# A change to a kernel

A Trainium2 kernel in Tile for eight cores. Each change is traced through the code before it is run; then its result is given, and at the end why.

## The inputs

From the reference program:

~~~python
D_MODEL = 1024
BATCH = 1
SEQ = 256
DEPTH = 2
CHUNK = 64
N_A = DEPTH // 2
N_B = DEPTH - N_A
N_DENSE = (DEPTH + 1) // 2
N_MOE = DEPTH // 2
GMLP_CHUNK = 128
A_FFN = 6 * D_MODEL
A_HALF = A_FFN // 2
A_GROUPS = 8
A_GROUP_DIM = A_HALF // A_GROUPS
B_HEAD_DIM = 64
B_HEADS = D_MODEL // B_HEAD_DIM
Q_BLOCK = 128
D_FF = ((8 * D_MODEL // 3 + 255) // 256) * 256
N_EXPERTS = 8
TOP_K = 2
D_EXPERT = 7 * D_MODEL // 2
RMS_EPS = 1e-6
NEG_INF = -1e30
kernel_name = "yoco_gmlp_fox_moe_trunk"
_drawn_inputs = setup_float32
def setup_float32(seed: int = 0) -> dict:
    key = jax.random.key(0)
    ks = jax.random.split(key, 24)
    def dense(k, shape, fan_in, s=1.0):
        return jax.random.normal(k, shape, jnp.float32) * (s * fan_in ** -0.5)
    def gain(k, shape):
        return 1.0 + 0.02 * jax.random.normal(k, shape, jnp.float32)
    return {
        "x": jax.random.normal(ks[0], (BATCH, SEQ, D_MODEL), jnp.float32),
        "a_norm_g": gain(ks[1], (N_A, D_MODEL)),
        "a_w_in": dense(ks[2], (N_A, D_MODEL, A_FFN), D_MODEL),
        "a_v_norm_g": gain(ks[3], (N_A, A_HALF)),
        "a_w_spatial": dense(ks[4], (N_A, A_GROUPS, GMLP_CHUNK, GMLP_CHUNK), GMLP_CHUNK, 0.5),
        "a_b_spatial": 1.0 + 0.1 * jax.random.normal(ks[5], (N_A, A_GROUPS, GMLP_CHUNK), jnp.float32),
        "a_w_out": dense(ks[6], (N_A, A_HALF, D_MODEL), A_HALF),
        "f_norm_g": gain(ks[7], (N_DENSE, D_MODEL)),
        "f_w_in": dense(ks[8], (N_DENSE, D_MODEL, 2 * D_FF), D_MODEL),
        "f_w_out": dense(ks[9], (N_DENSE, D_FF, D_MODEL), D_FF),
        "kv_norm_g": gain(ks[10], (D_MODEL,)),
        "kv_w": dense(ks[11], (D_MODEL, 2 * D_MODEL + B_HEADS), D_MODEL),
        "kv_b_f": 4.0 + 0.1 * jax.random.normal(ks[12], (B_HEADS,), jnp.float32),
        "k_norm_g": gain(ks[13], (B_HEAD_DIM,)),
        "b_norm_g": gain(ks[14], (N_B, D_MODEL)),
        "b_w_in": dense(ks[15], (N_B, D_MODEL, 2 * D_MODEL), D_MODEL),
        "q_norm_g": gain(ks[16], (N_B, B_HEAD_DIM)),
        "b_w_out": dense(ks[17], (N_B, D_MODEL, D_MODEL), D_MODEL),
        "m_norm_g": gain(ks[18], (N_MOE, D_MODEL)),
        "m_w_router": dense(ks[19], (N_MOE, D_MODEL, N_EXPERTS), D_MODEL),
        "m_w_in": dense(ks[20], (N_MOE, N_EXPERTS, D_MODEL, 2 * D_EXPERT), D_MODEL),
        "m_w_out": dense(ks[21], (N_MOE, N_EXPERTS, D_EXPERT, D_MODEL), D_EXPERT),
    }
def setup_float32(seed=0):
    import zlib
    import numpy as np
    out = dict(_drawn_inputs(seed))
    spreads = {}
    factors = {'a_v_norm_g': 3.438,
     'kv_norm_g': 8.0,
     'kv_b_f': 3.807,
     'k_norm_g': 5.066,
     'b_norm_g': 4.507,
     'q_norm_g': 8.0,
     'm_norm_g': 2.68}
    for name, (base, spread) in spreads.items():
        noise = np.random.default_rng([zlib.crc32(name.encode()), seed]).standard_normal(out[name].shape)
        drawn = base * np.exp(spread * noise) if base else spread * noise
        out[name] = __import__('jax').numpy.asarray(drawn.astype(out[name].dtype))
    for name, factor in factors.items():
        out[name] = (out[name] * factor).astype(out[name].dtype)
    return out
def setup_inputs():
    return {k: jnp.asarray(v).astype(jnp.bfloat16) for k, v in setup_float32(0).items()}
~~~

## The kernel

This version passes the check below. Parts that the changes do not touch are left out, as marked.

~~~python
import numpy as np
import concourse.bass as bass
from concourse import mybir
F32 = mybir.dt.float32
BF = mybir.dt.bfloat16
F16 = mybir.dt.float16
AF = mybir.ActivationFunctionType
OP = mybir.AluOpType
AX = mybir.AxisListType
GROUPS = [list(range(8))]
EPS = 1e-6
NEG = -1e30
CAP = 96
def input_shard_spec():
    e = ("core_a", "core_b", "hbm")
    return {
        "a_v_norm_g": (None, e),
        "a_w_spatial": (None, e, None, None),
        "a_b_spatial": (None, e, None),
        "a_w_out": (None, e, None),
        "f_norm_g": (None, e),
        "f_w_out": (None, e, None),
# ... lines 23 to 29 left out
def kernel(tc, ins, outs):
    nc = tc.nc
    V, S, G, PE, SP = nc.vector, nc.scalar, nc.gpsimd, nc.tensor, nc.sync
# ... lines 33 to 36 left out
    psum = es.enter_context(tc.psum_pool(name="psum", bufs=1))
    P0 = es.enter_context(tc.sbuf_pool(name="p0", bufs=1))
    PW = es.enter_context(tc.sbuf_pool(name="pw", bufs=1))
    def mm_ps(shape, dt=F32, tag="mm", bufs=4):
        return psum.tile(shape, dt, name="ps_" + tag, tag=tag, bufs=bufs)
    loads = []
    def load(dst, src, depth=3, q=None):
        i = (q or SP).dma_start(out=dst, in_=src)
        if depth is None:
            return i
        loads.append(i)
        if len(loads) > depth:
            tc.add_manual_dep(
                i.ins, loads[-1 - depth].ins.name,
                mybir.DependencyInfo(mybir.DependencyClass.Sync, mybir.DependencyReason.DATA),
                reason="bound the loads in flight",
            )
        return i
    def after(inst, anchor):
        tc.add_manual_dep(
            inst.ins, anchor.ins.name,
            mybir.DependencyInfo(mybir.DependencyClass.NoSync, mybir.DependencyReason.SCHED_ONLY),
            reason="order on the engine",
        )
        return inst
    ea = ExitStack()
    PK = ea.enter_context(tc.sbuf_pool(name="pk", bufs=1))
    eb = ExitStack()
    PA = eb.enter_context(tc.sbuf_pool(name="pa", bufs=1))
    S.preload_act_table_set("gelu_and_others")
    xtok = PA.tile([128, 2, 1024], BF, name="xtok", tag="snd1")
    x2 = ins["x"][0].rearrange("(c p) d -> p c d", p=128)
    wvs = [PW.tile([128, 4, 384], BF, name="wv%d" % i, tag="wi%s6" % "ab"[i]) for i in range(2)]
    wus = [PW.tile([128, 4, 384], BF, name="wu%d" % i, tag="wi%s7" % "ab"[i]) for i in range(2)]
    win = ins["a_w_in"][0].rearrange("(k p) n -> p k n", p=128)
    small = PA.tile([128, 8], BF, name="ga_bf")
    wsp = PA.tile([128, 128], BF, name="wsp")
    bsp = PA.tile([128, 128], BF, name="bsp")
    gvb = PA.tile([128, 3], BF, name="gvb")
    awo01 = PW.tile([128, 2, 1024], BF, name="awo01", tag="wod0")
    awo2 = PA.tile([128, 1, 1024], BF, name="awo2")
    awo = [awo01[:, 0, :], awo01[:, 1, :], awo2[:, 0, :]]
    awo_s = ins["a_w_out"][0].rearrange("(k p) n -> p k n", p=128)
    xown = PA.tile([128, 2, 128], BF, name="xown")
    gfb = PA.tile([128, 1], BF, name="gfb")
    gkv = PK.tile([128, 2, 8], BF, name="gkv")
    bfb = PK.tile([128, 2], BF, name="bfb")
    gkq = PK.tile([128, 2], BF, name="gkq")
    gmb = PK.tile([128, 1], BF, name="gmb")
    wrb = PK.tile([128, 8], BF, name="wrb")
    sel = P0.tile([128, 8], F32, name="sel")
# ... lines 88 to 99 left out
    for k in range(3):
        load(awo[k], awo_s[:, k, :])
    load(gfb[:], ins["f_norm_g"][0].unsqueeze(1), None)
    load(gkv[:, 0, :], ins["kv_norm_g"][:].rearrange("(k p) -> p k", p=128), None)
    load(gkv[:, 1, :], ins["b_norm_g"][0].rearrange("(k p) -> p k", p=128), None)
    kvraw = PA.tile([128, 8, 514], BF, name="kvraw")
# ... lines 106 to 112 left out
    fwi = PA.tile([128, 8, 704], BF, name="fwi")
# ... lines 114 to 122 left out
    fwo_t = PA.tile([128, 3, 1024], BF, name="fwo")
    fwo = [fwo_t[:, k, :] for k in range(3)]
    KF = [(0, 128), (128, 128), (256, 96)]
    for k, (o, n) in enumerate(KF):
        load(fwo_t[:n, k, :], ins["f_w_out"][0, o:o + n, :])
    load(gmb[:], ins["m_norm_g"][0].unsqueeze(1), None)
    load(wrb[:], ins["m_w_router"][0], None)
    load(sel[:], eye8[bass.ds(pid, 1), :].flatten().partition_broadcast(128), None)
    wo = PK.tile([128, 8, 128], BF, name="wo", tag="wo")
    load(wo[:], ins["b_w_out"][0].rearrange("(k p) n -> p k n", p=128))
    NJ = 14
    wia = [None] * NJ
    wib = [None] * NJ
    mwi = ins["m_w_in"][0, 0].rearrange("(k p) n -> p k n", p=128)
    mwo = ins["m_w_out"][0, 0].rearrange("(k p) n -> p k n", p=128)
    wod = [None] * NJ
    def load_in(j, pool):
        wia[j] = pool.tile([128, 8, 256], BF, name="wia%d" % j, tag="wia%d" % j)
        wib[j] = pool.tile([128, 8, 256], BF, name="wib%d" % j, tag="wib%d" % j)
        for k in (0, 4):
            load(wia[j][:, k:k + 4, :], mwi[:, k:k + 4, j * 256:j * 256 + 256])
            load(wib[j][:, k:k + 4, :], mwi[:, k:k + 4, 3584 + j * 256:3584 + j * 256 + 256])
    def load_out(j, pool, tag=None):
        wod[j] = pool.tile([128, 2, 1024], BF, name="wod%d" % j, tag=tag or "wod%d" % j)
        for k in range(2):
            load(wod[j][:, k, :], mwo[:, 2 * j + k, :])
    NE, NO1 = 8, 1
    for j in range(6):
        load_in(j, PW)
    E = mybir.EngineType
    es.enter_context(tc.manual_schedule(engines={E.PE, E.Activation, E.DVE, E.Pool}))
    nsel = P0.tile([2, 2, 128], F16, name="nsel")
    mh = P0.tile([128, 4], F32, name="mh")
    G.memset(mh[:], -0.5)
    idf = P0.tile([128, 128], F32, name="idf")
# ... lines 158 to 161 left out
    idb = P0.tile([128, 128], BF, name="idb")
    V.tensor_copy(idb[:], idf[:])
    idh = P0.tile([128, 128], F16, name="idh")
    V.tensor_copy(idh[:], idf[:])
    ones = P0.tile([128, 128], F32, name="ones")
    G.memset(ones[:], 1.0)
    tri = P0.tile([128, 128], F32, name="tri")
    G.memset(tri[:], 1.0)
    G.affine_select(out=tri[:], in_=tri[:], compare_op=OP.is_ge, fill=0.0, base=0, pattern=[[1, 128]], channel_multiplier=-1)
    stri = P0.tile([128, 128], F32, name="stri")
    G.memset(stri[:], 1.0)
    G.affine_select(out=stri[:], in_=stri[:], compare_op=OP.is_gt, fill=0.0, base=0, pattern=[[1, 128]], channel_multiplier=-1)
    cmask = P0.tile([128, 128], F32, name="cmask")
    G.memset(cmask[:], 0.0)
    G.affine_select(out=cmask[:], in_=cmask[:], compare_op=OP.is_ge, fill=NEG, base=0, pattern=[[-1, 128]], channel_multiplier=1)
    cmb = P0.tile([128, 128], BF, name="cmb")
    V.tensor_copy(cmb[:], cmask[:])
    iot = P0.tile([128, CAP], F32, name="iot")
    G.iota(iot[:], pattern=[[1, CAP]], base=0, channel_multiplier=0, allow_small_or_imprecise_dtypes=True)
    ga = PA.tile([128, 8], F32, name="ga")
    V.tensor_copy(ga[:], small[:])
    gv = PA.tile([128, 3], F32, name="gv")
    gf = PA.tile([128, 1], F32, name="gf")
    bB = PA.tile([128, 128], F32, name="bB")
    def rstd_of(ss, n, pool, nm):
        r = pool.tile([128, 1], F32, name=nm)
        V.tensor_scalar(r[:], ss, 1.0 / n, EPS, op0=OP.mult, op1=OP.add)
        G.tensor_tensor(r[:], r[:], mh[:, 0:1], op=OP.pow)
        return r
    def bcast_row(r, pool, nm):
        diag = pool.tile([128, 128], F32, name=nm + "_d", tag="diag")
        V.tensor_scalar(diag[:], idf[:], r[:], None, op0=OP.mult)
        ps = mm_ps([128, 128], tag="sm", bufs=2)
        PE.matmul(ps[:], lhsT=ones[:], rhs=diag[:], start=True, stop=True)
        R = pool.tile([128, 128], F32, name=nm, tag="R" + nm[-1])
        S.activation(R[:], ps[:], AF.Copy)
        return R
    class Block:
        def __init__(self, stream, outs):
            self.cm = tc.collective(replica_groups=GROUPS, shared_outs=outs, sems=len(outs), stream=stream)
            self.cc, self.outs, self.open = self.cm.__enter__(), outs, True
        def send(self, i, src, kind, pat):
            inc = self.cc.remote_dma_broadcast_einops(self.outs[i], src, remote_sem=self.cc.sems[i], **{kind: pat})
            self.cc.wait_inc(self.cc.sems[i], inc, acquire=[self.outs[i]])
            if self.open:
                self.cm.__exit__(None, None, None)
                self.open = False
    AG = "R p f -> S p R f"
    A2A = "R p S f -> S p R f"
    wT = PA.tile([128, 128], BF, name="wT")
    xhi = PK.tile([128, 8, 256], F16, name="xhi", tag="big0")
    xlo = PK.tile([128, 8, 256], F16, name="xlo", tag="big1")
    resid = PA.tile([128, 2, 128], F32, name="res0")
    rx = [None, None]
    def x_norm(c):
        scr = PA.tile([128, 1024], F32, name="scr", tag="snd0")
        ssx = PA.tile([128, 1], F32, name="ssx%d" % c)
        S.activation(scr[:], xtok[:, c, :], AF.Square, accum_out=ssx[:])
        rx[c] = rstd_of(ssx[:], 1024, PA, "rx%d" % c)
    def x_tr(c, q):
        sl = slice(c * 128, c * 128 + 128)
        pst = mm_ps([128, 4, 128], BF, tag="sm" if c else "tp", bufs=2)
        for i in range(4):
            k = q * 4 + i
            PE.transpose(pst[:, i, :], xtok[:, c, k * 128:k * 128 + 128], idb[:])
        for i in range(4):
            k = q * 4 + i
            S.activation(xhi[:, k, sl], pst[:, i, :], AF.Copy, scale=ga[:, k:k + 1])
        for i in range(4):
            k = q * 4 + i
            V.scalar_tensor_tensor(xlo[:, k, sl], pst[:, i, :], ga[:, k:k + 1], xhi[:, k, sl], op0=OP.mult, op1=OP.subtract)
    def own_and_w():
        pst = mm_ps([128, 3, 128], BF, tag="tp", bufs=2)
        PE.transpose(pst[:, 2, :], wsp[:], idb[:])
        for c in range(2):
            PE.transpose(pst[:, c, :], xown[:, c, :], idb[:])
        V.tensor_copy(resid[:], pst[:, 0:2, :])
        V.tensor_copy(wT[:], pst[:, 2, :])
        V.memset(wT[64:128, 0:64], 0.0)
    ssa = [PA.tile([128, 8, 1], F32, name="ssa%d" % c) for c in range(2)]
    vg, uu, pv, Rx = [None] * 2, [None] * 2, [None] * 2, [None] * 2
    def v_mm(c, ks):
        sl = slice(c * 128, c * 128 + 128)
        if ks[0] == 0:
            pv[c] = mm_ps([128, 384])
        for k in ks:
            PE.matmul(pv[c][:], lhsT=xhi[:, k, sl], rhs=wvs[k // 4][:, k % 4, :], start=(k == 0), stop=False)
            PE.matmul(pv[c][:], lhsT=xlo[:, k, sl], rhs=wvs[k // 4][:, k % 4, :], start=False, stop=(k == 7))
    def v_act(c):
        vg[c] = PA.tile([128, 384], F32, name="vg%d" % c, tag="vg%d" % c)
        S.activation(vg[c][:], pv[c][:], AF.Gelu, scale=rx[c][:])
        scr = PA.tile([128, 384], F32, name="scr2", tag="snd1")
        ssv = PA.tile([128, 1], F32, name="ssv%d" % c)
        V.scalar_tensor_tensor(scr[:], vg[c][:], 1.0, vg[c][:], op0=OP.mult, op1=OP.mult, accum_out=ssv[:])
        b1.send(c, ssv[:], "repeat", AG)
    def u_part(c, ms):
        sl = slice(c * 128, c * 128 + 128)
        if uu[c] is None:
            uu[c] = PA.tile([128, 3, 128], F32, name="uu%d" % c, tag="uu%d" % c)
        for m in ms:
            ps = mm_ps([128, 128])
            for k in range(8):
                PE.matmul(ps[:], lhsT=wus[k // 4][:, k % 4, m * 128:m * 128 + 128], rhs=xhi[:, k, sl], start=(k == 0), stop=False)
                PE.matmul(ps[:], lhsT=wus[k // 4][:, k % 4, m * 128:m * 128 + 128], rhs=xlo[:, k, sl], start=False, stop=(k == 7))
            up = PA.tile([128, 128], F32, name="up", tag="up", bufs=2)
            V.tensor_tensor(up[:], ps[:], Rx[c][:], op=OP.mult)
            S.activation(uu[c][:, m, :], up[:], AF.Gelu)
    snd = [None, None]
    rcv = [PA.tile([128, 8, 128], F32, name="rcv%d" % c) for c in range(2)]
    hTf = [PA.tile([128, 8, 129], F32, name="fT%d" % c) for c in range(2)]
    b1 = Block("b1", [ssa[0][:], ssa[1][:], rcv[0][:], rcv[1][:], hTf[0][:], hTf[1][:]])
    def out_partial(c, whi, wlo, wmat, kts, hook=None):
        n = len(kts)
        snd[c] = PA.tile([128, 8, 128], F32, name="snd%d" % c, tag="snd%d" % c)
        pss = [mm_ps([128, 2, 128]) for _ in range(4)]
        for ks in (range(n - 1), range(n - 1, n)):
            for hh in range(4):
                if hook is not None and ks[0] == n - 1 and hh in hook:
                    hook[hh]()
                for i in range(2):
                    d = hh * 2 + i
                    for k in ks:
                        kn = kts[k][1]
                        w = wmat[k][:kn, d * 128:d * 128 + 128]
                        PE.matmul(pss[hh][:, i, :], lhsT=w, rhs=whi[:kn, k, :], start=(k == 0 and i == 0), stop=False)
                        PE.matmul(pss[hh][:, i, :], lhsT=w, rhs=wlo[:kn, k, :], start=False, stop=(k == n - 1 and i == 1))
                if ks[0] == n - 1:
                    S.copy(snd[c][:, hh * 2:hh * 2 + 2, :], pss[hh][:])
    rv = [None, None]
    def v_norm(c, ssa):
        ssum = PA.tile([128, 1], F32, name="ssum%d" % c)
        V.tensor_reduce(ssum[:], ssa[:, :, 0], axis=AX.X, op=OP.add)
        rv[c] = rstd_of(ssum[:], 3072, PA, "rv%d" % c)
    def mid_v(c):
        vhi = PA.tile([128, 3, 128], F16, name="vhi%d" % c)
        vlo = PA.tile([128, 3, 128], F16, name="vlo%d" % c)
        ps = mm_ps([128, 3, 128])
        for m in range(3):
            vm = vg[c][:, m * 128:m * 128 + 128]
            S.activation(vhi[:, m, :], vm, AF.Copy, scale=rv[c][:])
            V.scalar_tensor_tensor(vlo[:, m, :], vm, rv[c][:], vhi[:, m, :], op0=OP.mult, op1=OP.subtract)
            PE.matmul(ps[:, m, :], lhsT=vhi[:, m, :], rhs=wT[:], start=True, stop=False)
            PE.matmul(ps[:, m, :], lhsT=vlo[:, m, :], rhs=wT[:], start=False, stop=True)
        return ps
    def mid_t(c, ps):
        thi = PA.tile([128, 3, 128], F16, name="thi%d" % c, tag="thi%d" % c)
        tlo = PA.tile([128, 3, 128], F16, name="tlo%d" % c, tag="tlo%d" % c)
        t2s = []
        for m in range(3):
            tt = PA.tile([128, 128], F32, name="tt", tag="tt", bufs=2)
            V.scalar_tensor_tensor(tt[:], ps[:, m, :], gv[:, m:m + 1], bB[:], op0=OP.mult, op1=OP.add)
            t2 = PA.tile([128, 128], F32, name="t2", tag="t2", bufs=3)
            V.tensor_tensor(t2[:], tt[:], uu[c][:, m, :], op=OP.mult)
            S.activation(thi[:, m, :], t2[:], AF.Copy)
            t2s.append(t2)
            if m:
                V.tensor_tensor(tlo[:, m - 1, :], t2s[m - 1][:], thi[:, m - 1, :], op=OP.subtract)
        V.tensor_tensor(tlo[:, 2, :], t2s[2][:], thi[:, 2, :], op=OP.subtract)
        return thi, tlo
    h = [[resid[:, c, :] for c in range(2)]]
    def send_partial(c, stage):
        blk, i = stage
        blk.send(i + c, snd[c][:], "rearrange", A2A)
    def reduce_scatter(c, nm, pool, lvl):
        red = PA.tile([128, 128], F32, name="red%d" % c)
        V.tensor_reduce(red[:], rcv[c][:].rearrange("p r t -> p t r"), axis=AX.X, op=OP.add)
        hn = pool.tile([128, 128], F32, name=nm + "%d" % c)
        V.tensor_tensor(hn[:], red[:], h[lvl][c], op=OP.add)
        if len(h) == lvl + 1:
            h.append([None, None])
        h[lvl + 1][c] = hn[:]
        return hn
    def share_a(c, hn, g, nm, pool):
        payf = pool.tile([128, 129], F32, name=nm + "p%d" % c)
        pay = payf[:].bitcast(F16)
        sq = pool.tile([128, 128], F32, name=nm + "q%d" % c)
        S.activation(sq[:], hn[:], AF.Square)
        if g is None:
            V.tensor_copy(pay[:, 0:128], hn[:])
            V.tensor_tensor(pay[:, 128:256], hn[:], pay[:, 0:128], op=OP.subtract)
        else:
            V.tensor_scalar(pay[:, 0:128], hn[:], g[:], None, op0=OP.mult)
            V.scalar_tensor_tensor(pay[:, 128:256], hn[:], g[:], pay[:, 0:128], op0=OP.mult, op1=OP.subtract)
        return payf, sq
    def share_b(c, payf, sq, nm, stage):
        ps = mm_ps([128, 1], tag="sm", bufs=2)
        PE.matmul(ps[:], lhsT=sq[:], rhs=ones[:, 0:1], start=True, stop=True)
        S.copy(payf[:, 128:129], ps[:])
        blk, i, dst = stage
        blk.send(i + c, payf[:], "repeat", AG)
        return dst[c][:].bitcast(F16), dst[c]
    def mean_sq(hT, pool, nm):
        ms = pool.tile([128, 1], F32, name=nm)
        V.tensor_reduce(ms[:], hT[:, :, 128], axis=AX.X, op=OP.add)
        return ms
    gkvf = PK.tile([128, 2, 8], F32, name="gkvf")
    gq = PK.tile([128, 1], F32, name="gq")
    gkqf = PK.tile([128, 2], F32, name="gkqf")
    bff = PK.tile([128, 2], F32, name="bff")
    gm = PK.tile([128, 1], F32, name="gm")
    wr = PK.tile([128, 8], F32, name="wr")
    w1 = PK.tile([128, 8, 514], F16, name="w1", tag="w1")
    w2 = PK.tile([128, 8, 258], F16, name="w2", tag="w2")
    def small_gains():
        V.tensor_copy(gkqf[:], gkq[:])
        V.scalar_tensor_tensor(gq[:], gkqf[:, 0:1], 0.125, gkqf[:, 1:2], op0=OP.mult, op1=OP.mult)
        V.tensor_copy(bff[:], bfb[:])
        V.tensor_copy(gm[:], gmb[:])
        V.tensor_copy(wr[:], wrb[:])
    def fold(ks):
        for k in ks:
            S.activation(w1[:, k, 0:258], kvraw[:, k, 0:258], AF.Copy, scale=gkvf[:, 0, k:k + 1])
            V.tensor_scalar(w1[:, k, 258:514], kvraw[:, k, 258:514], gkvf[:, 1, k:k + 1], None, op0=OP.mult)
            V.scalar_tensor_tensor(w2[:, k, 130:258], kvraw[:, k, 258:386], gkvf[:, 1, k:k + 1], w1[:, k, 258:386], op0=OP.mult, op1=OP.subtract)
            V.scalar_tensor_tensor(w2[:, k, 0:130], kvraw[:, k, 0:130], gkvf[:, 0, k:k + 1], w1[:, k, 0:130], op0=OP.mult, op1=OP.subtract)
    MF = [(0, 128), (128, 128), (256, 96)]
    fps = [[None] * 3, [None] * 3]
    Rf = [None, None]
    fhi, flo = [None, None], [None, None]
    rf = [None, None]
    def f_norm_a(c):
        rf[c] = rstd_of(mean_sq(hs[c], PA, "msf%d" % c)[:], 1024, PA, "rf%d" % c)
    def f_norm_b(c):
        Rf[c] = bcast_row(rf[c], PA, "Rf%d" % c)
    def f_mm(c, m, ys=(0, 1)):
        o, n = MF[m]
        if ys[0] == 0:
            fps[c][m] = mm_ps([128, 2, 128])
        for y in ys:
            for k in range(8):
                for z in range(2):
                    PE.matmul(fps[c][m][:n, y, :], lhsT=fwi[:, k, y * 352 + o:y * 352 + o + n], rhs=hT[c][:, k, z * 128:z * 128 + 128], start=(k == 0 and z == 0), stop=(k == 7 and z == 1))
    def f_gate(c, m, filler=None):
        o, n = MF[m]
        if m == 0:
            fhi[c] = PA.tile([128, 3, 128], F16, name="fhi%d" % c, tag="thi%d" % c)
            flo[c] = PA.tile([128, 3, 128], F16, name="flo%d" % c, tag="tlo%d" % c)
        ab = PA.tile([128, 2, 128], F32, name="fab", tag="vg%d" % (m % 2))
        V.tensor_tensor(ab[:n], fps[c][m][:n], Rf[c][:n].unsqueeze(1).to_broadcast([n, 2, 128]), op=OP.mult)
        sut = PA.tile([128, 3, 128], F32, name="sut", tag="uu%d" % (m % 2))
        s, u, t = sut[:, 0, :], sut[:, 1, :], sut[:, 2, :]
        S.activation(s[:n], ab[:n, 0, :], AF.Tanh, scale=0.5)
        V.scalar_tensor_tensor(u[:n], ab[:n, 0, :], 0.5, ab[:n, 1, :], op0=OP.mult, op1=OP.mult)
        V.scalar_tensor_tensor(t[:n], s[:n], 1.0, u[:n], op0=OP.add, op1=OP.mult)
        S.activation(fhi[c][:n, m, :], t[:n], AF.Copy)
        if filler is not None:
            filler()
        V.tensor_tensor(flo[c][:n, m, :], t[:n], fhi[c][:n, m, :], op=OP.subtract)
    KA = [(0, 128), (128, 128), (256, 128)]
    hT, hT2, hs, hs2 = [[None, None] for _ in range(4)]
    warm_n = [0]
    def warm(n):
        ps = mm_ps([128, 4, 128], tag="sm", bufs=2)
        for _ in range(n):
            PE.matmul(ps[:], lhsT=idb[:], rhs=idb[:].unsqueeze(1).to_broadcast([128, 4, 128]), start=True, stop=True)
    def finish_a(c, nm, pool, lvl, g, key):
        hn = reduce_scatter(c, nm, pool, lvl)
        return share_a(c, hn, g, key, pool)
    sh, pm = [None, None], [None, None]
    kTf, b2 = [], []
    def open_b2():
        kTf.extend(PK.tile([128, 8, 129], F32, name="kT%d" % c, tag="big%d" % c) for c in range(2))
        b2.append(Block("b2", [rcv[0][:], rcv[1][:], kTf[0][:], kTf[1][:]]))
    def set_pm(c):
        pm[c] = mid_v(c)
    def set_sh(c, *a):
        sh[c] = finish_a(c, *a)
    def set_hT(c):
        hT[c], hs[c] = share_b(c, sh[c][0], sh[c][1], "f", (b1, 4, hTf))
    def set_hT2(c):
        hT2[c], hs2[c] = share_b(c, sh[c][0], sh[c][1], "k", (b2[0], 2, kTf))
    x_tr(0, 0)
    x_norm(0)
    x_tr(0, 1)
    x_tr(1, 0)
    x_tr(1, 1)
    x_norm(1)
    v_mm(0, range(0, 8))
    v_mm(1, range(0, 8))
    Rx[0] = bcast_row(rx[0], PA, "Rx0")
    Rx[1] = bcast_row(rx[1], PA, "Rx1")
    v_act(0)
    u_part(0, [0])
    v_act(1)
    own_and_w()
    V.tensor_copy(gv[:], gvb[:])
    V.tensor_copy(bB[:], bsp[:])
    u_part(0, [1])
    u_part(0, [2])
    v_norm(0, ssa[0])
    set_pm(0)
    mt0 = mid_t(0, pm[0])
    u_part(1, [0])
    u_part(1, [1])
    v_norm(1, ssa[1])
    V.tensor_copy(gkvf[:], gkv[:])
    V.tensor_copy(gf[:], gfb[:])
    u_part(1, [2])
    out_partial(0, mt0[0], mt0[1], awo, KA, {1: lambda: set_pm(1)})
    send_partial(0, (b1, 2))
    mt1 = mid_t(1, pm[1])
    fold([0])
    out_partial(1, mt1[0], mt1[1], awo, KA, {0: lambda: set_sh(0, "h1", PA, 0, gf, "f"), 3: lambda: set_hT(0)})
    send_partial(1, (b1, 2))
    load_in(6, PW)
    load_in(7, PW)
    load_out(0, PW)
    warm(6)
    f_mm(0, 0)
    f_norm_a(0)
    set_sh(1, "h1", PA, 0, gf, "f")
    f_norm_b(0)
    f_mm(0, 1, (0,))
    set_hT(1)
    f_mm(0, 1, (1,))
    open_b2()
    f_gate(0, 0, lambda: fold([1]))
    small_gains()
    f_mm(0, 2)
    f_gate(0, 1, lambda: fold([2]))
    f_norm_a(1)
    fold([3])
    f_mm(1, 0)
    f_gate(0, 2)
    f_norm_b(1)
    out_partial(0, fhi[0], flo[0], fwo, KF)
    send_partial(0, (b2[0], 0))
    f_gate(1, 0, lambda: fold([4]))
    fold([5])
    f_mm(1, 1)
    f_mm(1, 2)
    f_gate(1, 1, lambda: fold([6]))
    f_gate(1, 2)
    S.preload_act_table_set("natural_log_exp_and_others")
    out_partial(1, fhi[1], flo[1], fwo, KF, {0: lambda: set_sh(0, "h2", PK, 1, None, "k"), 3: lambda: set_hT2(0)})
    send_partial(1, (b2[0], 0))
    fold([7])
    set_sh(1, "h2", PK, 1, None, "k")
    eb.close()
    el = ExitStack()
    PD = el.enter_context(tc.sbuf_pool(name="pd", bufs=1, reuse_waits="tile"))
    for j in range(NE, NJ):
        load_in(j, PD)
    NO = 8
    for j in range(NO1, NO):
        load_out(j, PD)
    kT = PK.tile([128, 256], F32, name="kT")
    qT = PK.tile([128, 256], F32, name="qT")
    cumh = PK.tile([2, 256], F16, name="cumh")
    cuml = PK.tile([2, 256], F16, name="cuml")
# ... lines 512 to 514 left out
    oT = [PK.tile([128, 8, 128], F16, name="oT%d" % c) for c in range(2)]
    xtf = [PK.tile([128, 8, 73], F32, name="xt%d" % c) for c in range(2)]
    xt = [t[:].bitcast(F16) for t in xtf]
    def b_r(c):
        msq = mean_sq(hs2[c], PK, "msq%d" % c)
        V.tensor_scalar(msq[:], msq[:], 1.0 / 1024, EPS, op0=OP.mult, op1=OP.add)
        r = PK.tile([128, 1], F32, name="rk%d" % c)
        G.tensor_tensor(r[:], msq[:], mh[:, 0:1], op=OP.pow)
        em = PK.tile([128, 1], F32, name="em%d" % c)
        V.tensor_scalar(em[:], msq[:], EPS, None, op0=OP.mult)
        nr = PK.tile([128, 1], F32, name="nr%d" % c)
        V.tensor_scalar(nr[:], r[:], -1.0, None, op0=OP.mult)
        st[c].update(r=r, em=em, nr=nr)
    def b_proj(c, hooks):
# ... lines 529 to 532 left out
        for k in range(8):
            if k in hooks:
                hooks[k]()
            hi, lo = hh[:, k, 0:128], hh[:, k, 128:256]
            PE.matmul(p1[:], lhsT=hi, rhs=w1[:, k, 0:258], start=(k == 0), stop=False)
            PE.matmul(p1[:, 0:130], lhsT=hi, rhs=w2[:, k, 0:130], start=False, stop=False)
            PE.matmul(p1[:, 0:130], lhsT=lo, rhs=w1[:, k, 0:130], start=False, stop=(k == 7))
        if 8 in hooks:
            hooks[8]()
        for k in range(8):
            hi, lo = hh[:, k, 0:128], hh[:, k, 128:256]
            PE.matmul(p2[:], lhsT=hi, rhs=w1[:, k, 258:514], start=(k == 0), stop=False)
            PE.matmul(p2[:, 0:128], lhsT=hi, rhs=w2[:, k, 130:258], start=False, stop=False)
            PE.matmul(p2[:, 0:128], lhsT=lo, rhs=w1[:, k, 258:386], start=False, stop=(k == 7))
    def b_norm(c):
        T0 = slice(c * 128, c * 128 + 128)
        p1, p2, r = st[c]["p1"], st[c]["p2"], st[c]["r"]
        ss = PK.tile([128, 4], F32, name="ss4", tag="ss4")
        scr = PK.tile([128, 4, 64], F32, name="scr", tag="scr3")
        f = PK.tile([128, 2], F32, name="fg", tag="fg")
        V.scalar_tensor_tensor(f[:], p1[:, 128:130], r[:], bff[:], op0=OP.mult, op1=OP.add)
        fa = PK.tile([128, 2], F32, name="fga", tag="fga")
# ... lines 555 to 559 left out
        xx = PK.tile([128, 4], F32, name="xx", tag="xx")
        V.tensor_scalar(xx[:], ss[:], 1.0 / 64, st[c]["em"][:], op0=OP.mult, op1=OP.add)
        y = PK.tile([128, 4], F32, name="y", tag="y")
# ... lines 563 to 566 left out
        t = PK.tile([128, 4], F32, name="t", tag="t")
# ... lines 568 to 571 left out
        for j, p in enumerate((p1, p2)):
            a = PK.tile([128, 128], F32, name="a%d" % j, tag="a%d" % j)
            V.tensor_tensor(a[:].rearrange("p (h d) -> p h d", h=2), p[:, 0:128].rearrange("p (h d) -> p h d", h=2), y[:, 2 * j:2 * j + 2].unsqueeze(2).to_broadcast([128, 2, 64]), op=OP.mult)
            st[c]["a"].append(a)
        nlf[c] = PK.tile([128, 2], F32, name="nlf%d" % c)
        V.scalar_tensor_tensor(nlf[c][:], f[:], 0.0, fa[:], op0=OP.min, op1=OP.subtract)
    def b_tr(c):
        T0 = slice(c * 128, c * 128 + 128)
        for a, dst in zip(st[c]["a"], (kT, qT)):
            pt = mm_ps([128, 128], tag="tp", bufs=2)
            PE.transpose(pt[:], a[:], idf[:])
            if dst is kT:
                S.copy(dst[:, T0], pt[:])
            else:
                V.tensor_scalar(dst[:, T0], pt[:], gq[:], None, op0=OP.mult)
        pc = mm_ps([2, 128], tag="sm", bufs=2)
        PE.matmul(pc[:], lhsT=nlf[c][:], rhs=tri[:], start=True, stop=(c == 0))
        if c == 1:
            PE.matmul(pc[:], lhsT=nlf[0][:], rhs=ones[:], start=False, stop=True)
        V.tensor_copy(cumh[:, T0], pc[:])
        V.tensor_tensor(cuml[:, T0], pc[:], cumh[:, T0], op=OP.subtract)
    def b_gate(c):
        vv[c] = PK.tile([128, 128], F16, name="vv%d" % c)
        S.activation(vv[c][:], st[c]["p1"][:, 130:258], AF.Copy, scale=st[c]["r"][:])
        sg = PK.tile([128, 128], F32, name="sg", tag="sg", bufs=2)
        S.activation(sg[:], st[c]["p2"][:, 128:256], AF.Exp, scale=st[c]["nr"][:])
        V.tensor_scalar(sg[:], sg[:], 1.0, None, op0=OP.add)
        V.reciprocal(sg[:], sg[:])
        st[c]["sg"] = sg
    def b_qk(c):
        T0 = slice(c * 128, c * 128 + 128)
        nk = (c + 1) * 128
        pls = [mm_ps([128, 256]) for i in range(2)]
        for i in range(2):
            PE.matmul(pls[i][:, 0:nk], lhsT=qT[i * 64:i * 64 + 64, T0], rhs=kT[i * 64:i * 64 + 64, 0:nk], start=True, stop=False)
            PE.matmul(pls[i][:, c * 128:nk], lhsT=idb[:], rhs=cmb[:], start=False, stop=False)
            PE.matmul(pls[i][:, 0:nk], lhsT=nsel[:, i, :], rhs=cumh[:, 0:nk], start=False, stop=False)
            PE.matmul(pls[i][:, 0:nk], lhsT=nsel[:, i, :], rhs=cuml[:, 0:nk], start=False, stop=True)
        st[c]["pls"] = pls
    def b_soft(c):
        nk, pls = (c + 1) * 128, st[c]["pls"]
        nm = PK.tile([128, 2], F32, name="nm", tag="nm")
        for i in range(2):
            V.tensor_reduce(nm[:, i:i + 1], pls[i][:, 0:nk], axis=AX.X, op=OP.max, negate=True)
        pr = PK.tile([128, 2, 256], F16, name="pr", tag="pr", bufs=2)
        sm = PK.tile([128, 2], F32, name="sm", tag="smx", bufs=2)
        for i in range(2):
            S.activation(pr[:, i, 0:nk], pls[i][:, 0:nk], AF.Exp, bias=nm[:, i:i + 1], accum_out=sm[:, i:i + 1])
        V.reciprocal(sm[:], sm[:])
        st[c].update(pr=pr, sm=sm)
    def b_pv(c):
        pr, sm, sg = st[c]["pr"], st[c]["sm"], st[c]["sg"]
        pT = PK.tile([128, 4, 128], F16, name="pT", tag="pT")
        pt = mm_ps([128, 4, 128], F16, tag="tp", bufs=2)
        po = mm_ps([128, 128], tag="sm", bufs=2)
        og = PK.tile([128, 128], F16, name="og", tag="og")
        for i in range(2):
            for b in range(c + 1):
                PE.transpose(pt[:, i * 2 + b, :], pr[:, i, b * 128:b * 128 + 128], idh[:])
            (S.copy if i else V.tensor_copy)(pT[:, i * 2:i * 2 + c + 1, :], pt[:, i * 2:i * 2 + c + 1, :])
        for i in range(2):
            for b in range(c + 1):
                PE.matmul(po[:, i * 64:i * 64 + 64], lhsT=pT[:, i * 2 + b, :], rhs=vv[b][:, i * 64:i * 64 + 64], start=(b == 0), stop=(b == c))
        for i in range(2):
            V.scalar_tensor_tensor(og[:, i * 64:i * 64 + 64], po[:, i * 64:i * 64 + 64], sm[:, i:i + 1], sg[:, i * 64:i * 64 + 64], op0=OP.mult, op1=OP.mult)
        pt = mm_ps([128, 128], F16, tag="tp", bufs=2)
        PE.transpose(pt[:], og[:], idh[:])
        pay = PK.tile([128, 128], F16, name="opay%d" % c)
        V.tensor_copy(pay[:], pt[:])
        b3[0].send(c, pay[:], "repeat", AG)
    h3t = P0.tile([128, 2, 128], F32, name="h3t")
    def B_out(c):
        ps = mm_ps([128, 128], tag="mm")
        for k in range(8):
            PE.matmul(ps[:], lhsT=wo[:, k, :], rhs=oT[c][:, k, :], start=(k == 0), stop=(k == 7))
        h3 = PK.tile([128, 128], F32, name="h3_%d" % c)
        V.tensor_tensor(h3[:], ps[:], h[2][c], op=OP.add)
        xg = PK.tile([128, 128], F32, name="xg%d" % c)
        S.activation(xg[:], h3[:], AF.Copy, scale=gm[:])
        sq = PK.tile([128, 128], F32, name="sq%d" % c)
        V.tensor_tensor(sq[:], h3[:], h3[:], op=OP.mult)
        pr = mm_ps([128, 16], tag="sm", bufs=2)
        PE.matmul(pr[:, 0:8], lhsT=xg[:], rhs=wr[:], start=True, stop=True)
        PE.matmul(pr[:, 8:9], lhsT=sq[:], rhs=ones[:, 0:1], start=True, stop=True)
        xpf = PK.tile([128, 73], F32, name="xp%d" % c)
        xp = xpf[:].bitcast(F16)
        V.tensor_copy(xpf[:, 64:73], pr[:, 0:9])
        pt = mm_ps([128, 128], tag="tp", bufs=2)
        PE.transpose(pt[:], xg[:], idf[:])
        S.copy(xp[:, 0:128], pt[:])
        b3[0].send(2 + c, xpf[:], "repeat", AG)
        pt = mm_ps([128, 128], tag="tp", bufs=2)
        PE.transpose(pt[:], h3[:], idf[:])
        V.tensor_copy(h3t[:, c, :], pt[:])
    def tr_qk(c):
        b_tr(c)
        b_qk(c)
    b_r(0)
    b_proj(0, {5: lambda: set_hT2(1)})
    b3.append(Block("b3", [oT[0][:], oT[1][:], xtf[0][:], xtf[1][:]]))
    b_norm(0)
    b_gate(0)
    b_r(1)
    b_proj(1, {8: lambda: tr_qk(0)})
    b_soft(0)
    b_norm(1)
    warm(6)
    b_tr(1)
    b_gate(1)
# ... lines 681 to 685 left out
    B_out(0)
    warm(6)
    B_out(1)
    warm(8)
    msk = P0.tile([128, 2, 8], F32, name="msk")
    gat = P0.tile([128, 2, 8], F32, name="gat")
    r3 = [None, None]
    for c in range(2):
        lg9 = PK.tile([128, 9], F32, name="lg9_%d" % c)
        V.tensor_reduce(lg9[:], xtf[c][:, :, 64:73].rearrange("p r e -> p e r"), axis=AX.X, op=OP.add)
        r3[c] = rstd_of(lg9[:, 8:9], 1024, P0, "r3_%d" % c)
        top = PK.tile([128, 8], F32, name="top%d" % c)
        V.max(top[:], lg9[:, 0:8])
        V.tensor_scalar(msk[:, c, :], lg9[:, 0:8], top[:, 1:2], None, op0=OP.is_ge)
        mid = PK.tile([128, 1], F32, name="mid%d" % c)
        V.tensor_tensor(mid[:], top[:, 0:1], top[:, 1:2], op=OP.add)
        dd = PK.tile([128, 8], F32, name="dd%d" % c)
# ... lines 703 to 706 left out
        V.tensor_tensor(gat[:, c, :], dd[:], msk[:, c, :], op=OP.mult)
    pp = mm_ps([128, 2, 8], tag="sm", bufs=2)
    PE.matmul(pp[:, 0, :], lhsT=stri[:], rhs=msk[:, 0, :], start=True, stop=True)
    PE.matmul(pp[:, 1, :], lhsT=stri[:], rhs=msk[:, 1, :], start=True, stop=False)
    PE.matmul(pp[:, 1, :], lhsT=ones[:], rhs=msk[:, 0, :], start=False, stop=True)
    pos = P0.tile([128, 2, 8], F32, name="pos")
    V.tensor_copy(pos[:], pp[:])
    px, own = [None, None], [None, None]
    for c in range(2):
        own[c] = own_p = P0.tile([128, 2], F32, name="ownp%d" % c)
        scr = PK.tile([128, 8], F32, name="scr4", tag="scr4")
        V.scalar_tensor_tensor(scr[:], pos[:, c, :], 1.0, sel[:], op0=OP.mult, op1=OP.mult, accum_out=own_p[:, 0:1])
        V.scalar_tensor_tensor(scr[:], msk[:, c, :], r3[c][:], sel[:], op0=OP.mult, op1=OP.mult, accum_out=own_p[:, 1:2])
        px[c] = P0.tile([128, CAP], F16, name="px%d" % c)
        V.tensor_scalar(px[c][:], iot[:], own_p[:, 0:1], own_p[:, 1:2], op0=OP.is_equal, op1=OP.mult)
    pc = mm_ps([128, 8], tag="sm", bufs=2)
    for c in range(2):
        PE.matmul(pc[:], lhsT=ones[:], rhs=msk[:, c, :], start=(c == 0), stop=(c == 1))
    cntf = P0.tile([1, 1], F32, name="cntf")
    V.tensor_reduce(cntf[:], pc[0:1, :], axis=AX.X, op=OP.max)
    cnt = P0.tile([1, 1], mybir.dt.int32, name="cnt")
    V.tensor_copy(cnt[:], cntf[:])
    xs = P0.tile([128, 8, CAP], BF, name="xs")
    for hh in range(2):
        ps = mm_ps([128, 4, CAP])
        for i in range(4):
            d = hh * 4 + i
            for c in range(2):
                PE.matmul(ps[:, i, :], lhsT=xt[c][:, d, 0:128], rhs=px[c][:], start=(c == 0), stop=(c == 1))
        (S.copy if hh else V.tensor_copy)(xs[:, hh * 4:hh * 4 + 4, :], ps[:])
    pgT = P0.tile([CAP, 8, 2, 128], F16, name="pgT")
    pgs = {}
    def combine_rows(e):
        pgs[e] = P0.tile([128, 2, CAP], F16, name="pg", tag="pg", bufs=2)
        for c in range(2):
            V.tensor_scalar(pgs[e][:, c, :], iot[:], pos[:, c, e:e + 1], gat[:, c, e:e + 1], op0=OP.is_equal, op1=OP.mult)
    def combine_matrix(e):
        pt = mm_ps([CAP, 2, 128], F16, tag="tp", bufs=2)
        for c in range(2):
            PE.transpose(pt[:, c, :], pgs[e][:, c, :], idh[:])
        S.copy(pgT[:, e, :, :], pt[:])
    py = [mm_ps([CAP, 512], tag="mm"), mm_ps([CAP, 512], tag="mm")]
    LATE = {8: (0, "wia0"), 9: (0, "wib0"), 10: (1, "wia1"), 11: (1, "wib1"), 12: (2, "wia2"), 13: (2, "wib2")}
    def up(j, e):
        ps = mm_ps([128, 2, CAP], tag="mm")
        for z, w in enumerate((wia[j], wib[j])):
            for k in range(8):
                PE.matmul(ps[:, z, :], lhsT=w[:, k, e * 128:e * 128 + 128], rhs=xs[:, k, :], start=(k == 0), stop=(k == 7))
        sl = P0.tile([128, CAP], F32, name="sl", tag="sl", bufs=2)
        S.activation(sl[:], ps[:, 0, :], AF.Silu)
        tb = P0.tile([128, CAP], BF, name="tb", tag="tb", bufs=3)
        V.tensor_tensor(tb[:], sl[:], ps[:, 1, :], op=OP.mult)
        return tb
    def down(j, e, tb):
        for n in range(2):
            PE.matmul(py[n][:], lhsT=tb[:], rhs=wod[j][:, e, n * 512:n * 512 + 512], start=(j == 0 and e == 0), stop=(j == NJ - 1 and e == 1))
    def slots_beyond(n):
        px2 = [PK.tile([128, CAP], F16, name="px2_%d" % c, tag="px2_%d" % c) for c in range(2)]
        for c in range(2):
            V.tensor_scalar(own[c][:, 0:1], own[c][:, 0:1], -float(CAP), None, op0=OP.add)
            V.tensor_scalar(pos[:, c, :], pos[:, c, :], -float(CAP), None, op0=OP.add)
            V.tensor_scalar(px2[c][:], iot[:], own[c][:, 0:1], own[c][:, 1:2], op0=OP.is_equal, op1=OP.mult)
        xs2 = PK.tile([128, 8, CAP], BF, name="xs2", tag="w2")
        for d in range(8):
            ps = mm_ps([128, CAP], tag="tp", bufs=2)
            for c in range(2):
                PE.matmul(ps[:], lhsT=xt[c][:, d, 0:128], rhs=px2[c][:], start=(c == 0), stop=(c == 1))
            V.tensor_copy(xs2[:, d, :], ps[:])
        py2 = [mm_ps([CAP, 512], tag="sm", bufs=2) for _ in range(2)]
        for s in range(28):
            o = s * 128
            wab = PK.tile([128, 2, 8, 128], BF, name="wab", tag="big%d" % (s % 2))
            wo2 = PK.tile([128, 1024], BF, name="wo2", tag=("wo", "w1")[s % 2])
            SP.dma_start(out=wab[:, 0], in_=mwi[:, :, o:o + 128])
            SP.dma_start(out=wab[:, 1], in_=mwi[:, :, 3584 + o:3584 + o + 128])
            SP.dma_start(out=wo2[:], in_=mwo[:, s, :])
            ps = mm_ps([128, 2, CAP], tag="tp", bufs=2)
            for z in range(2):
                for k in range(8):
                    PE.matmul(ps[:, z, :], lhsT=wab[:, z, k, :], rhs=xs2[:, k, :], start=(k == 0), stop=(k == 7))
            sl = PK.tile([128, CAP], F32, name="sl2", tag="a0")
            S.activation(sl[:], ps[:, 0, :], AF.Silu)
            tb = PK.tile([128, CAP], BF, name="tb2", tag="a1")
            V.tensor_tensor(tb[:], sl[:], ps[:, 1, :], op=OP.mult)
            for i in range(2):
                PE.matmul(py2[i][:], lhsT=tb[:], rhs=wo2[:, i * 512:i * 512 + 512], start=(s == 0), stop=(s == 27))
        yb2 = PK.tile([CAP, 1024], BF, name="yb2", tag="big0")
        for i in range(2):
            V.tensor_copy(yb2[:, i * 512:i * 512 + 512], py2[i][:])
        yr2 = PK.tile([CAP, 8, 128], BF, name="yr2", tag="big1")
        b5 = Block("b5", [yr2[:]])
        b5.send(0, yb2[:].rearrange("p (r d) -> p r d", r=8), "rearrange", A2A)
        po = mm_ps([128, 2, 128], tag="tp", bufs=2)
        for e in range(8):
            pg2 = PK.tile([128, 2, CAP], F16, name="pg2", tag="w2")
            pgt2 = PK.tile([CAP, 2, 128], F16, name="pgt2", tag="wo")
            pt = mm_ps([CAP, 2, 128], F16, tag="tp", bufs=2)
            for c in range(2):
                V.tensor_scalar(pg2[:, c, :], iot[:], pos[:, c, e:e + 1], gat[:, c, e:e + 1], op0=OP.is_equal, op1=OP.mult)
                PE.transpose(pt[:, c, :], pg2[:, c, :], idh[:])
            S.copy(pgt2[:], pt[:])
            for c in range(2):
                PE.matmul(po[:, c, :], lhsT=pgt2[:, c, :], rhs=yr2[:, e, :], start=(e == 0 and c == 0), stop=(e == 7 and c == 1))
        V.tensor_tensor(h3t[:], h3t[:], po[:], op=OP.add)
        if CAP * (n + 1) < 256:
            with tc.If(many > CAP * (n + 1)):
                slots_beyond(n + 1)
    yr = PW.tile([CAP, 8, 128], BF, name="yr", tag="wib3")
    oall = PW.tile([128, 2, 8, 128], BF, name="oall", tag="wia4")
    yb = PW.tile([CAP, 1024], BF, name="yb", tag="wia3")
    ob = P0.tile([128, 2, 128], BF, name="ob")
    prev = None
    def steps(j):
        nonlocal prev
        for e in range(2):
            tb = up(j, e)
            if prev is not None:
                down(*prev)
            prev = (j, e, tb)
        if 2 <= j < 10:
            combine_rows(j - 2)
        if 3 <= j < 11:
            combine_matrix(j - 3)
    JB = 11
    for j in range(JB):
        steps(j)
        for jj, (s_, tag) in LATE.items():
            if s_ == j - 1:
                load_out(jj, PW, tag)
        if j == 4:
            many = nc.values_load(cnt[:], min_val=0, max_val=256)
    down(*prev)
    def rest():
        nonlocal prev
        prev = None
        b4 = Block("b4", [yr[:], oall[:]])
        for j in range(JB, NJ):
            steps(j)
        down(*prev)
        S.copy(yb[:, 0:512], py[0][:])
        V.tensor_copy(yb[:, 512:1024], py[1][:])
        b4.send(0, yb[:].rearrange("p (r d) -> p r d", r=8), "rearrange", A2A)
        ps = mm_ps([128, 2, 128])
# ... lines 850 to 853 left out
        b4.send(1, ob[:], "repeat", "R p c d -> S p c R d")
    with tc.If(many > CAP, preferred_fallthrough_block=False) as cmp:
        slots_beyond(1)
        rest()
# ... lines 858 to 860 left out
    for c in range(2):
        (SP if c else nc.scalar).dma_start(out=o2[:, c, :], in_=oall[:, c].rearrange("p r d -> p (r d)"))
    el.close()
    ea.close()
    es.close()
~~~

## The check

Each version is built for the chip and then run in the instruction-level simulator with its race detector on. The run must end, and the outputs must be finite and agree with the reference within bounds. A version can fail by a data race, a semaphore race, a deadlock, NaN or inf, wrong values, a read of memory that it has not written, or a refusal by the build. The simulator fills memory that was never written with NaN and refuses most reads of bytes that still belong to an earlier tile. Tile gives a tile its slot at its first write; tiles of one tag take their slots in the order in which the code first writes them, while other ready work may be reordered; a deadlock over slots is found when the kernel is built. The race detector takes semaphore waits and drains, with what follows from them, as order. Queue order serves between TensorE's matmuls and transposes, except in the row-tile case below; on another engine it does not order a compute instruction's write after an earlier compute instruction's read, whatever the distance. It also counts as data races, when nothing orders them, two engines on one PSUM bank and 32-partition quadrant, reads included; two matmuls from different row tiles of one tiling mode into one bank and quadrant; and two Pool instructions in which different Q7 cores both read or both write the same 16 partitions, the cores being counted from each operand's start partition. A wait on an engine's compute instruction covers its earlier compute instructions. Most reads of SBUF or PSUM bytes last written under another tensor's name are refused, padding included.

## Change 1, to the kernel above

~~~diff
--- before.py
+++ after.py
@@ -218,12 +218,15 @@
         ssx = PA.tile([128, 1], F32, name="ssx%d" % c)
         S.activation(scr[:], xtok[:, c, :], AF.Square, accum_out=ssx[:])
         rx[c] = rstd_of(ssx[:], 1024, PA, "rx%d" % c)
+    xps = {}
     def x_tr(c, q):
-        sl = slice(c * 128, c * 128 + 128)
-        pst = mm_ps([128, 4, 128], BF, tag="sm" if c else "tp", bufs=2)
+        pst = xps[c, q] = mm_ps([128, 4, 128], BF, tag="sm" if c else "tp", bufs=2)
         for i in range(4):
             k = q * 4 + i
             PE.transpose(pst[:, i, :], xtok[:, c, k * 128:k * 128 + 128], idb[:])
+    def x_cp(c, q):
+        sl = slice(c * 128, c * 128 + 128)
+        pst = xps[c, q]
         for i in range(4):
             k = q * 4 + i
             S.activation(xhi[:, k, sl], pst[:, i, :], AF.Copy, scale=ga[:, k:k + 1])
@@ -295,7 +298,7 @@
     def mid_v(c):
         vhi = PA.tile([128, 3, 128], F16, name="vhi%d" % c)
         vlo = PA.tile([128, 3, 128], F16, name="vlo%d" % c)
-        ps = mm_ps([128, 3, 128])
+        ps = mm_ps([128, 3, 128], tag="tp", bufs=2)
         for m in range(3):
             vm = vg[c][:, m * 128:m * 128 + 128]
             S.activation(vhi[:, m, :], vm, AF.Copy, scale=rv[c][:])
@@ -346,7 +349,7 @@
     def share_b(c, payf, sq, nm, stage):
         ps = mm_ps([128, 1], tag="sm", bufs=2)
         PE.matmul(ps[:], lhsT=sq[:], rhs=ones[:, 0:1], start=True, stop=True)
-        S.copy(payf[:, 128:129], ps[:])
+        V.tensor_copy(payf[:, 128:129], ps[:])
         blk, i, dst = stage
         blk.send(i + c, payf[:], "repeat", AG)
         return dst[c][:].bitcast(F16), dst[c]
@@ -430,72 +433,80 @@
         hT[c], hs[c] = share_b(c, sh[c][0], sh[c][1], "f", (b1, 4, hTf))
     def set_hT2(c):
         hT2[c], hs2[c] = share_b(c, sh[c][0], sh[c][1], "k", (b2[0], 2, kTf))
+    x_norm(0)
     x_tr(0, 0)
-    x_norm(0)
     x_tr(0, 1)
+    x_cp(0, 0)
+    x_cp(0, 1)
+    x_norm(1)
     x_tr(1, 0)
     x_tr(1, 1)
-    x_norm(1)
+    x_cp(1, 0)
     v_mm(0, range(0, 8))
+    v_act(0)
+    x_cp(1, 1)
     v_mm(1, range(0, 8))
+    v_act(1)
     Rx[0] = bcast_row(rx[0], PA, "Rx0")
+    u_part(0, [0])
     Rx[1] = bcast_row(rx[1], PA, "Rx1")
-    v_act(0)
-    u_part(0, [0])
-    v_act(1)
+    u_part(0, [1])
+    u_part(0, [2])
     own_and_w()
     V.tensor_copy(gv[:], gvb[:])
     V.tensor_copy(bB[:], bsp[:])
-    u_part(0, [1])
-    u_part(0, [2])
     v_norm(0, ssa[0])
+    u_part(1, [0])
     set_pm(0)
+    u_part(1, [1])
     mt0 = mid_t(0, pm[0])
-    u_part(1, [0])
-    u_part(1, [1])
+    u_part(1, [2])
     v_norm(1, ssa[1])
     V.tensor_copy(gkvf[:], gkv[:])
     V.tensor_copy(gf[:], gfb[:])
-    u_part(1, [2])
-    out_partial(0, mt0[0], mt0[1], awo, KA, {1: lambda: set_pm(1)})
+    set_pm(1)
+    out_partial(0, mt0[0], mt0[1], awo, KA)
     send_partial(0, (b1, 2))
     mt1 = mid_t(1, pm[1])
-    fold([0])
-    out_partial(1, mt1[0], mt1[1], awo, KA, {0: lambda: set_sh(0, "h1", PA, 0, gf, "f"), 3: lambda: set_hT(0)})
+    out_partial(1, mt1[0], mt1[1], awo, KA, {0: lambda: set_sh(0, "h1", PA, 0, gf, "f"), 2: lambda: set_hT(0)})
     send_partial(1, (b1, 2))
     load_in(6, PW)
     load_in(7, PW)
     load_out(0, PW)
-    warm(6)
+    warm(4)
+    fold([0, 1])
     f_mm(0, 0)
     f_norm_a(0)
+    f_mm(0, 1, (0,))
+    f_norm_b(0)
+    fold([2])
     set_sh(1, "h1", PA, 0, gf, "f")
-    f_norm_b(0)
-    f_mm(0, 1, (0,))
+    f_mm(0, 1, (1,))
     set_hT(1)
-    f_mm(0, 1, (1,))
     open_b2()
-    f_gate(0, 0, lambda: fold([1]))
+    f_gate(0, 0)
+    f_mm(0, 2)
+    f_gate(0, 1)
     small_gains()
-    f_mm(0, 2)
-    f_gate(0, 1, lambda: fold([2]))
-    f_norm_a(1)
-    fold([3])
-    f_mm(1, 0)
     f_gate(0, 2)
-    f_norm_b(1)
     out_partial(0, fhi[0], flo[0], fwo, KF)
     send_partial(0, (b2[0], 0))
-    f_gate(1, 0, lambda: fold([4]))
+    f_norm_a(1)
+    f_mm(1, 0)
+    f_norm_b(1)
+    fold([3, 4])
+    f_mm(1, 1)
+    f_gate(1, 0)
     fold([5])
-    f_mm(1, 1)
+    f_gate(1, 1)
+    set_sh(0, "h2", PK, 1, None, "k")
     f_mm(1, 2)
-    f_gate(1, 1, lambda: fold([6]))
+    set_hT2(0)
     f_gate(1, 2)
+    out_partial(1, fhi[1], flo[1], fwo, KF)
+    send_partial(1, (b2[0], 0))
     S.preload_act_table_set("natural_log_exp_and_others")
-    out_partial(1, fhi[1], flo[1], fwo, KF, {0: lambda: set_sh(0, "h2", PK, 1, None, "k"), 3: lambda: set_hT2(0)})
-    send_partial(1, (b2[0], 0))
-    fold([7])
+    fold([6, 7])
     set_sh(1, "h2", PK, 1, None, "k")
     eb.close()
     el = ExitStack()
@@ -746,6 +757,8 @@
             PE.transpose(pt[:, c, :], pgs[e][:, c, :], idh[:])
         S.copy(pgT[:, e, :, :], pt[:])
     py = [mm_ps([CAP, 512], tag="mm"), mm_ps([CAP, 512], tag="mm")]
+    yT = [mm_ps([128, 4, CAP], tag="sm", bufs=2) for _ in range(2)]
+    JT = 11
     LATE = {8: (0, "wia0"), 9: (0, "wib0"), 10: (1, "wia1"), 11: (1, "wib1"), 12: (2, "wia2"), 13: (2, "wib2")}
     def up(j, e):
         ps = mm_ps([128, 2, CAP], tag="mm")
@@ -758,8 +771,20 @@
         V.tensor_tensor(tb[:], sl[:], ps[:, 1, :], op=OP.mult)
         return tb
     def down(j, e, tb):
+        if j < JT:
+            for d in range(8):
+                PE.matmul(yT[d // 4][:, d % 4, :], lhsT=wod[j][:, e, d * 128:d * 128 + 128], rhs=tb[:], start=(j == 0 and e == 0 and d % 4 == 0), stop=(j == JT - 1 and e == 1 and d % 4 == 3))
+            return
         for n in range(2):
-            PE.matmul(py[n][:], lhsT=tb[:], rhs=wod[j][:, e, n * 512:n * 512 + 512], start=(j == 0 and e == 0), stop=(j == NJ - 1 and e == 1))
+            PE.matmul(py[n][:], lhsT=tb[:], rhs=wod[j][:, e, n * 512:n * 512 + 512], start=False, stop=(j == NJ - 1 and e == 1))
+    def turn():
+        yTh = PK.tile([128, 8, CAP], F16, name="yTh", tag="w2")
+        (V.tensor_copy)(yTh[:, 0:4, :], yT[0][:])
+        S.copy(yTh[:, 4:8, :], yT[1][:])
+        return yTh
+    def turn_mm(yTh):
+        for d in range(8):
+            PE.matmul(py[d // 4][:, d % 4 * 128:d % 4 * 128 + 128], lhsT=yTh[:, d, :], rhs=idh[:], start=(d % 4 == 0), stop=False)
     def slots_beyond(n):
         px2 = [PK.tile([128, CAP], F16, name="px2_%d" % c, tag="px2_%d" % c) for c in range(2)]
         for c in range(2):
@@ -815,19 +840,23 @@
     oall = PW.tile([128, 2, 8, 128], BF, name="oall", tag="wia4")
     yb = PW.tile([CAP, 1024], BF, name="yb", tag="wia3")
     ob = P0.tile([128, 2, 128], BF, name="ob")
-    prev = None
+    prev = yTh = None
     def steps(j):
-        nonlocal prev
+        nonlocal prev, yTh
         for e in range(2):
             tb = up(j, e)
             if prev is not None:
+                if prev[:2] == (JT, 0):
+                    turn_mm(yTh)
                 down(*prev)
+                if prev[:2] == (JT - 1, 1):
+                    yTh = turn()
             prev = (j, e, tb)
         if 2 <= j < 10:
             combine_rows(j - 2)
         if 3 <= j < 11:
             combine_matrix(j - 3)
-    JB = 11
+    JB = 12
     for j in range(JB):
         steps(j)
         for jj, (s_, tag) in LATE.items():
~~~

### Trace

1. The hunks in order.
 - `x_tr` is split. Transposes stay in it, the copies go to `x_cp`, and the dict `xps` carries the PSUM tile (`tp` for c=0, `sm` for c=1).
 - `mid_v` takes its tile from `tp` (2 bufs) instead of `mm`.
 - `share_b` copies its PSUM column with VectorE instead of ScalarE.
 - The main sequence is reordered: norms, `x_cp`, `v_act`, `u_part`, `set_pm`, `fold`, `f_mm`, `f_gate`, `set_sh`, `set_hT2`, the table preload.
 - New `yT` (two `sm` banks), `JT = 11`, a two-way `down`, `turn` (SBUF `yTh`, tag `w2`) and `turn_mm`.
 - `steps` calls `turn` and `turn_mm`. `JB` goes from 11 to 12.

2. Ordering frame. PE, Activation, DVE and Pool run under `manual_schedule`, so each takes its work in the written order. A slot deadlock needs a tile whose slot is freed only by an access written later. Each tag is walked with that test.

3. Opening. `tp`: x_tr(0,0) slot 0, x_tr(0,1) slot 1, both read by `x_cp(0,0)` and `x_cp(0,1)` before anything else asks for `tp`. `sm`: x_tr(1,0) slot 0, x_tr(1,1) slot 1. The next `sm` requests are `bcast_row` for Rx0 and Rx1, written after `x_cp(1,0)` and `x_cp(1,1)`. Does `v_mm(1)` read xhi before it is written? `x_cp(1,1)` stands before `v_mm(1, range(0, 8))`, and both c=0 copies stand before `v_mm(0...)`. Every `k` of both halves has its writer first.

4. Tag `snd1` holds `xtok`, then `scr2` in `v_act`. `v_act(0)` now comes much earlier. Does it overwrite xtok while it is wanted? The readers are `x_norm(0)`, `x_norm(1)` and the four `x_tr` calls, all written before `v_act(0)`. Tile makes the first write of scr2 wait for them, and none of them waits for scr2. `snd0` holds the `x_norm` scratch and then snd[0] in `out_partial(0)`, later still.

5. Middle stage. `own_and_w` fills `resid` and `wT` before `set_pm(0)`, and gv and bB precede `mid_t(0, ...)`. `Rx[1]` is made before `u_part(1, [0])`. `tp` continues: own_and_w slot 0, pm0 slot 1, pm1 slot 0. The own_and_w tile was read by two VectorE copies before `set_pm(1)`, so pm1 can start. pm0 and pm1 lie in different banks, so VectorE's reads in `mid_t(0)` and TensorE's writes for pm1 do not share a bank. The tile is 3·128·4 = 1536 bytes, within 2 KiB. Three groups with `start=True` in one bank run one after another, each complete before the next; a later start clears bits and not data, as the Trainium skill's PSUM page states.

6. `out_partial(0)` needs four `mm` slots. Earlier `mm` tiles are pv0, pv1 and six `u_part` tiles; their readers (`v_act`, the `up` multiply) are all written earlier. With pm out of `mm`, nothing holds a slot past this point. `mt1` is made after `out_partial(0)` from pm1 in `tp` and from uu[1], whose third part was written earlier.

7. `share_b`: `V.tensor_copy(payf[:, 128:129], ps[:])` is a one-input fp32 PSUM read to SBUF, legal for VectorE. The column is bytes 512 to 515 of the row; `pay[:, 0:256]` covers 0 to 511. The send waits for both as accesses of payf.

8. Sends. Block b1: indices 0, 1, 2, then 4 (`set_hT(0)`, now hook 2), then 3, then 5, the former sequence. Block b2: 0, 2, 1, 3, again the same, since `set_hT2(0)` still precedes `send_partial(1, (b2[0], 0))`. Does `open_b2` offer rcv or kTf too early? rcv[1] is last read by `set_sh(1, "h1", ...)`, written before `set_hT(1)` and `open_b2()`; xhi and xlo end with `u_part(1, [2])`. The local waits stand before the outs are exposed.

9. `set_sh(0, "h2", ...)` now follows `f_gate(1, 1)`. It reads rcv[0] after b2's send 0, and `h[1][0]`, made by the h1 call. `sh[0]` is overwritten only after `set_hT(0)` used it. The `len(h) == lvl + 1` append fires for c=0 first, then c=1 finds the list. No core needs a peer step that itself waits on this one: send 0 is already written on every core.

10. Dense stage. `mm` holds f_mm(0,0), (0,1), (0,2), all read by three `f_gate` calls before `out_partial(0, fhi...)` takes four. For c=1 the three gates likewise precede `out_partial(1...)`. `Rf[0]` is made before `f_gate(0, 0)`, `Rf[1]` before `f_gate(1, 0)`. In `f_mm(0, 1)` the y=1 start comes after y=0 is complete. Folds are [0,1], [2], [3,4], [5], [6,7]: each k once, after `gkvf` is written, before `eb.close()` gives up kvraw. All Tanh uses of `f_gate` precede the preload of the log/exp set. `small_gains` runs before the B stage.

11. `yT`: [128, 4, 96] F32 is 1536 bytes, one bank each. Who else uses `sm` during the loop? pp and pc are read into `pos` and `cntf` earlier; `combine_matrix` uses `tp`; `up` uses `mm`. Thus yT can hold both slots. `slots_beyond` wants two `sm` slots for py2, written after `turn` has read yT.

12. `down` for j<11: lhsT is wod [128, 128 columns], rhs tb [128, 96], out [128, 96]; operands are both bf16. At (0,0), d=0 starts bank 0 and clears its bits; d=1, 2, 3 find clear bits and overwrite. d=4 does the same for bank 1. From (0,1) on everything adds. Could d=1 add onto stale data? Its columns lie in the same bank and the same four quadrants that d=0 cleared, so no. The last addition is (10,1), with stop at d=3 and d=7.

13. Loop by hand. j=0, e=0: up, prev None. j=0, e=1: up, down(0,0). Middle, j=5, e=0: down(4,1). j=11, e=0: up(11,0), down(10,1), then `turn()`. j=11, e=1: up(11,1), prev is (11,0), so `turn_mm(yTh)` and then down(11,0). After the loop down(11,1) runs. With `JB = 12` all of this lies before the If. `rest` sets prev to None and runs j=12, 13, so neither test on prev fires again, and both branches add to the same py.

14. `turn_mm`: lhsT yTh[:, d, :] [128, 96] F16, rhs idh F16, out [96, 128]. This turns channel by slot into slot by channel at columns d%4·128, the layout down uses. Starts at d=0 and d=4 clear each bank over three quadrants; the rest overwrite. All 512 columns of each bank are covered before `start=False` additions, and py is stopped at (13,1). Rounding to F16 is finer than the later bf16 `yb`; with the drawn weight scales the values are of order ten, far from F16's range.

15. py now gets its slots at `turn_mm`, not at j=0. `up` used all four `mm` slots until then. Those tiles' readers, Silu and the multiply, are written with each `up`, so two slots come free; later ups rotate over the other two, as does `ps` in rest (partly left out).

16. `yTh` in PK tag `w2`: 8·96·2 = 1536 bytes against 4128. The old w2 is last read in `b_proj`, long before. Both halves 0:4 and 4:8 are written before turn_mm reads them. VectorE reads yT[0] and ScalarE yT[1], separate banks. xs2 in `slots_beyond` takes the slot after turn_mm's reads, which precede the If. `nonlocal prev, yTh` binds to `prev = yTh = None`.

17. Weighing. No fault was met. The riskiest new access is the accumulation of py without a start in `down`; it is closed by `if prev[:2] == (JT, 0): turn_mm(yTh)` standing just before `down(*prev)`. Next is the `sm` occupancy by yT, closed by the absence of any written `sm` tile between pc and `turn`. The forecast is that the version passes.

Verdict before the run: it passes the check (chance of passing: 89 in 100).

### Result

The version passed the check.

## Why change 1 passed

A near version deadlocked:

~~~text
concourse.bass_interp.DeadlockException: Deadlock detected!
Tile ps_mm_589 (needed by I-614, InstMatmult from kernel.py::289) is waiting for a slot of tag 'mm' of pool 'psum' (bufs=4); all of that tag's slots are held by ps_mm_572, ps_mm_586, ps_mm_587, ps_mm_588.
Tile wod0_749 (needed by I-750, InstDMACopy from kernel.py::44) is waiting for a slot of tag 'wod0' (without tag= or offset=, a tile's tag is its name) of pool 'pw' (bufs=1); all of that tag's slots are held by awo01_121.
If the tiles on a line above must be live at the same time, raise bufs= for their tag or give some of them another tag.
[cut]
~~~

From that version to this one:

~~~diff
--- before.py
+++ after.py
@@ -299,5 +299,5 @@
         vhi = PA.tile([128, 3, 128], F16, name="vhi%d" % c)
         vlo = PA.tile([128, 3, 128], F16, name="vlo%d" % c)
-        ps = mm_ps([128, 3, 128])
+        ps = mm_ps([128, 3, 128], tag="tp", bufs=2)
         for m in range(3):
             vm = vg[c][:, m * 128:m * 128 + 128]
~~~

The place most likely to break is the `mm` tag, which has four slots. The sequence now calls `set_pm(1)` before `out_partial(0, mt0[0], mt0[1], awo, KA)`, and the reader of that tile, `mid_t(1, pm[1])`, stands after it. `out_partial` takes four tiles at once, `pss = [mm_ps([128, 2, 128]) for _ in range(4)]`, and its first pass writes all four before any `S.copy(snd[c]...)` frees one. A pm1 tile in `mm` would leave three slots.

The line that keeps it right is `ps = mm_ps([128, 3, 128], tag="tp", bufs=2)`. In `tp`, pm1 takes the slot that `own_and_w` used, whose copies are already written, and no `mm` slot is held by a tile whose reader comes later.

The near version differs only in that line. Its message has `ps_mm_589` waiting while `ps_mm_572`, `ps_mm_586`, `ps_mm_587` and `ps_mm_588` hold `mm`. The first is pm1 and the other three are the first `pss` tiles, if tiles and instructions share one count, as `wod0_749` and I-750 suggest. After 572 come the twelve instructions of `mid_v` (573 to 584), snd[0] (585) and the four `pss` tiles (586 to 589). Eight matmuls for each of hh=0, 1 and 2 (590 to 613) then make I-614 the first write of the fourth tile. `wod0_749` waits behind it, because `awo01_121` is still to be read in the blocked `out_partial`.

Before the change the hook `{1: lambda: set_pm(1)}` ran in the second pass, after the hh=0 copy had freed a slot. The rule comes from the message and the code: when all of a tag's slots are held by tiles whose last readers wait behind the write that needs a slot, the build stops.

The trace in hindsight. Step 6 decided it: `out_partial(0)` needs four `mm` slots and "With pm out of `mm`, nothing holds a slot past this point". Step 5 supplies the other half, pm1 in `tp` slot 0 after the `own_and_w` copies. The last step ranks py and yT as riskiest, while the near version broke at the place step 6 closed.



Recounted: six `u_part` tiles, 1536 bytes for each yT tile, 1536 against 4128 bytes for `yTh`, and send orders 0, 1, 2, 4, 3, 5 and 0, 2, 1, 3. Step 14's "of order ten" is a guess, and step 15 touches left-out lines of `rest`. The pass shows that neither broke the check for these inputs in the simulator, though it does not show how large the values are; behaviour on the chip was not run.

To carry over. When a reordering puts a PSUM tile's producer before a routine that takes every slot of that tile's tag at once, check that the tile's last reader is written before the routine, or that the tile uses another tag with a free slot.
